# A change to a kernel

A Trainium2 kernel in raw Bass. Each change is traced through the code before it is run; then its result is given, and at the end why.

## The inputs

From the reference program:

~~~python
D_MODEL = 2048
BATCH = 1
SEQ = 256
DEPTH = 2
CHUNK = 64
N_MIXERS = 2
N_ATTN_LAYERS = (DEPTH + 1) // 2
N_GLA_LAYERS = DEPTH // 2
DIFF_HEAD_DIM = 128
DIFF_HEADS = D_MODEL // (2 * DIFF_HEAD_DIM)
Q_BLOCK = 128
GLA_HEADS = 4
GLA_KEY_DIM = D_MODEL // 2
GLA_VAL_DIM = D_MODEL
GLA_DK = GLA_KEY_DIM // GLA_HEADS
GLA_DV = GLA_VAL_DIM // GLA_HEADS
GLA_GATE_RANK = 16
GLA_GATE_TAU = 16.0
D_FF = 4 * D_MODEL
DN_ALPHA = (2.0 * DEPTH) ** 0.25
DN_BETA = (8.0 * DEPTH) ** -0.25
LN_EPS = 1e-5
RMS_EPS = 1e-6
kernel_name = "hybrid_diffattn_gla_deepnorm_encoder"
_drawn_inputs = setup_inputs
def setup_inputs(seed: int = 0) -> dict:
    key = jax.random.key(seed)
    ks = jax.random.split(key, 20)
    D = D_MODEL
    NA, NG = N_ATTN_LAYERS, N_GLA_LAYERS
    def nrm(k, shape, scale):
        return jax.random.normal(k, shape, jnp.float32) * scale
    x = nrm(ks[0], (BATCH, SEQ, D), 1.0)
    qk_cols = 4 * DIFF_HEADS * DIFF_HEAD_DIM
    v_cols = 2 * DIFF_HEADS * DIFF_HEAD_DIM
    attn_w_qkv = jnp.concatenate(
        [nrm(ks[1], (NA, D, qk_cols), D ** -0.5),
         nrm(ks[2], (NA, D, v_cols), D ** -0.5 * DN_BETA)], axis=-1)
    attn_w_o = nrm(ks[3], (NA, v_cols, D), v_cols ** -0.5 * DN_BETA)
    attn_lambda = nrm(ks[4], (NA, 4, DIFF_HEAD_DIM), 0.1)
    attn_subln = 1.0 + nrm(ks[5], (NA, 2 * DIFF_HEAD_DIM), 0.01)
    gla_w_in = jnp.concatenate(
        [nrm(ks[6], (NG, D, 2 * GLA_KEY_DIM), D ** -0.5),
         nrm(ks[7], (NG, D, GLA_VAL_DIM), D ** -0.5 * DN_BETA),
         nrm(ks[8], (NG, D, GLA_VAL_DIM), D ** -0.5),
         nrm(ks[9], (NG, D, GLA_GATE_RANK), D ** -0.5)], axis=-1)
    gla_w_gk2 = nrm(ks[10], (NG, GLA_GATE_RANK, GLA_KEY_DIM), GLA_GATE_RANK ** -0.5)
    gla_b_gk = nrm(ks[11], (NG, GLA_KEY_DIM), 0.01)
    gla_norm = 1.0 + nrm(ks[12], (NG, GLA_DV), 0.01)
    gla_w_o = nrm(ks[13], (NG, GLA_VAL_DIM, D), GLA_VAL_DIM ** -0.5 * DN_BETA)
    mlp_w1 = nrm(ks[14], (DEPTH, D, D_FF), D ** -0.5 * DN_BETA)
    mlp_w2 = nrm(ks[15], (DEPTH, D_FF, D), D_FF ** -0.5 * DN_BETA)
    ln_g = 1.0 + nrm(ks[16], (DEPTH, 2, D), 0.01)
    ln_b = nrm(ks[17], (DEPTH, 2, D), 0.01)
    return {"x": x,
            "attn_w_qkv": attn_w_qkv, "attn_w_o": attn_w_o,
            "attn_lambda": attn_lambda, "attn_subln": attn_subln,
            "gla_w_in": gla_w_in, "gla_w_gk2": gla_w_gk2, "gla_b_gk": gla_b_gk,
            "gla_norm": gla_norm, "gla_w_o": gla_w_o,
            "mlp_w1": mlp_w1, "mlp_w2": mlp_w2,
            "ln_g": ln_g, "ln_b": ln_b}
def setup_inputs(seed=0):
    import zlib
    import numpy as np
    out = dict(_drawn_inputs(seed))
    spreads = {}
    factors = {'attn_subln': 8.0, 'gla_b_gk': 8.0, 'gla_norm': 8.0, 'ln_g': 2.692, 'ln_b': 2.732}
    for name, (base, spread) in spreads.items():
        noise = np.random.default_rng([zlib.crc32(name.encode()), seed]).standard_normal(out[name].shape)
        drawn = base * np.exp(spread * noise) if base else spread * noise
        out[name] = __import__('jax').numpy.asarray(drawn.astype(out[name].dtype))
    for name, factor in factors.items():
        out[name] = (out[name] * factor).astype(out[name].dtype)
    return out
~~~

## The kernel

This version passes the check below. Parts that the changes do not touch are left out, as marked.

~~~python
import math
from contextlib import ExitStack
import concourse.bass as bass
from concourse import mybir
F32 = mybir.dt.float32
F32R = mybir.dt.float32r
ALU = mybir.AluOpType
ACT = mybir.ActivationFunctionType
P = 128
D = 2048
SEQ = 256
TB = SEQ // P
KT = D // P
COLS = 512
TILES = 4
KPT = KT // TILES
QUARTERS = D // COLS
DEPTH = 2
FF = 4 * D
CHUNKS = FF // D
# ... lines 21 to 32 left out
RANK = 16
TAU = 16.0
GLA_Q_SCALE = DK ** -0.5
# ... lines 36 to 59 stand in the diff
    ctx = ExitStack()
    with ctx:
        def sb(name, shape, dt=F32):
# ... lines 63 to 65 left out
        raw = sb("raw", [P, TILES, KPT, COLS])
        hi = sb("hi", [P, TILES, KPT, COLS], F32R)
        lo = sb("lo", [P, TILES, KPT, COLS], F32R)
        X = sb("X", [P, KT, 2, SEQ], F32R)
        res = sb("res", [P, TB, D])
# ... lines 71 to 73 left out
        F = nc.alloc_sbuf_tensor_at("F", [P, KT, 2, SEQ], F32R, offset=f_at)
# ... lines 75 to 83 left out
        ln_stats = sb("ln_stats", [P, TB, QUARTERS, 6])
# ... lines 85 to 137 left out
        ps = ctx.enter_context(nc.psum_tensor("ps", [P, 8, COLS], F32))
        x_loaded = [sem(f"x_loaded{q}") for q in range(QUARTERS)]
        raw_full = [sem(f"raw_full{j}") for j in range(TILES)]
# ... lines 141 to 148 left out
        hi_ready = sem("hi_ready")
        lo_ready = sem("lo_ready")
# ... lines 151 to 153 left out
        halves_added = sem("halves_added")
        res_added = sem("res_added")
        ln_dve = sem("ln_dve")
# ... lines 157 to 168 left out
        form_lo = sem("form_lo")
        w_summed = sem("w_summed")
# ... lines 171 to 225 left out
        w_2 = [mlp_w2[m].rearrange("(t p) n -> p t n", p=P) for m in range(DEPTH)]
        x_rows = x[0].rearrange("(t p) n -> p t n", p=P)
        out_rows = out[0].rearrange("(t p) n -> p t n", p=P)
        def blk(t):
            return slice(t * P, (t + 1) * P)
        def place(L, i):
            return (i % TB, i // TB) if L == 0 else (i // QUARTERS, i % QUARTERS)
        block = ctx.enter_context(nc.Block())
        @block.sync
        def _(sp):
            def load_group(g, w, col, row=0):
                for j in range(TILES):
# ... lines 238 to 252 stand in the diff
                for t in range(TB):
                    sp.dma_start(res[:, t, c], x_rows[:, t, c]).then_inc(x_loaded[q], 16)
                if q:
                    sp.dma_start(raw[:, q], w_qkv[:, KPT * q:KPT * (q + 1), 0:COLS]).then_inc(raw_full[q], 16)
            load_group(1, w_qkv, D)
            with sp.Fori(0, PAIRS - 1) as c:
                load_group(3 * c + 2, w_qkv, 2 * D + COLS * c)
                load_group(3 * c + 3, w_qkv, COLS * c + COLS)
                load_group(3 * c + 4, w_qkv, COLS * c + (D + COLS))
            load_group(3 * PAIRS - 1, w_qkv, 2 * D + COLS * (PAIRS - 1))
            with sp.Fori(0, QUARTERS) as q:
                load_group(q + G_WO, w_o, COLS * q)
            def load_mlp(m):
# ... lines 266 to 275 stand in the diff
            with sp.Fori(0, GLA_HEADS) as h:
                load_group(2 * h + G_VR, w_in, COLS * h + 2 * KEY)
                load_group(2 * h + (G_VR + 1), w_in, COLS * h + (2 * KEY + D))
            with sp.Fori(0, QUARTERS) as q:
                load_group(q + G_GWO, w_go, COLS * q)
            load_mlp(1)
            for i in range(TB * QUARTERS):
                t, q = place(4, i)
                c = slice(q * COLS, (q + 1) * COLS)
                sp.wait_ge(ln_quarter, 8 * 3 + i + 1)
                sp.dma_start(out_rows[:, t, c], res[:, t, c]).then_inc(out_stored, 16)
            sp.wait_ge(out_stored, 16 * TB * QUARTERS)
        @block.gpsimd
        def _(pool):
# ... lines 290 to 333 left out
            pool.wait_ge(w_used, 4 * (G_MLP[0] + STEP * (CHUNKS - 1) + 6))
# ... lines 335 to 378 left out
        def _(pe):
            def mm(o, w, m, start, stop):
                return pe.matmul(o, w, m, start=start, stop=stop)
            def rows_pass(g, t, acts, after=None):
                acc = ps[:, 4 * t, :]
                for j in range(TILES):
                    if t == 0:
                        pe.wait_ge(lo_ready, 4 * g + j + 1)
                    for k in range(KPT):
                        a = 4 * j + k
                        first, last = a == 0, a == KT - 1
                        mm(acc, acts[:, a, 0, blk(t)], hi[:, j, k, :], first, False)
                        mm(acc, acts[:, a, 0, blk(t)], lo[:, j, k, :], False, False)
                        m = mm(acc, acts[:, a, 1, blk(t)], hi[:, j, k, :], False, last)
                    if t == 1:
                        m.then_inc(w_used, 1)
                    elif j == TILES - 1:
                        m.then_inc(first_block_done, 1)
                    if after and (t, j) in after:
                        after[t, j]()
            def rows_late(g, acts, ready, bank_free, after=None):
                for t, tiles in ((0, (0, 1, 2)), (1, (0, 1, 2)), (0, (3,)), (1, (3,))):
                    for j in tiles:
# ... lines 402 to 406 left out
                        acc = ps[:, 4 * t, :]
# ... lines 408 to 444 left out
            def cols_by_block(g, L, after=None):
                turn = {(0, 1, 3): 4, (0, 3, 0): 5, (1, 0, 1): 6, (1, 1, 1): 7}
                for t in range(TB):
                    for j in range(TILES):
# ... lines 449 to 453 left out
                        for k in range(KPT):
                            a = 4 * j + k
                            for i in range(4):
                                acc = ps[:, i, :].rearrange("p (s t) -> p s t", s=2)
# ... lines 458 to 493 left out
            def scores(n, hp, c):
                pe.wait_ge(halves_added, 4 * c + 4)
# ... lines 496 to 507 left out
            def weigh_values(n, hp, c):
# ... lines 509 to 513 left out
                mm(o[:, SEQ:], mixedT[:, hp, blk(2)], v_rows[:, 1, col], False, True).then_inc(pv_done, 1)
# ... lines 515 to 524 left out
            def v_group(g, c):
                pe.wait_ge(halves_added, 4 * c + 2)
                rows_pass(g, 0, X, {(0, 1): lambda: scores(2 * c, 0, c)})
                pe.wait_ge(halves_added, 4 * c + 4)
# ... lines 529 to 550 left out
            def out_groups(g0, r0, n, acts):
                with pe.Fori(0, n) as q:
                    pe.wait_ge(res_added, 2 * q + (2 * r0 - 1))
                    rows_pass(q + g0, 0, acts)
                    pe.wait_ge(res_added, 2 * q + 2 * r0)
                    rows_pass(q + g0, 1, acts)
            def last_out_group(g, r, acts, L):
                pe.wait_ge(res_added, 2 * r - 1)
                rows_pass(g, 0, acts)
                pe.wait_ge(res_added, 2 * r)
                if L == 4:
                    rows_pass(g, 1, acts)
                    return
                rows_pass(g, 1, acts, {(1, 1): lambda: (turn_quarter(L, 0), turn_quarter(L, 1)),
# ... lines 565 to 579 stand in the diff
                def mm(o, w, m, first, last):
                    return pe.matmul(o, w, m, start=first, stop=last or not start, skip_group_check=not start)
                acc = ps[:, bank, :]
                pe.wait_ge(hi_ready, 4 * g + p + 1)
                for k in range(KPT):
                    a_hi, a_lo = stationary(k)
                    mm(acc, a_hi, hi[:, p % TILES, k, :], start and k == 0, False)
                    mm(acc, a_lo, hi[:, p % TILES, k, :], False, False)
                pe.wait_ge(lo_ready, 4 * g + p + 1)
                for k in range(KPT):
# ... lines 590 to 628 stand in the diff
                pe.wait_ge(res_added, 2 * r - 2)
                rows_pass(g, 0, F)
                pe.wait_ge(halves_added, 2 * n)
# ... lines 632 to 657 stand in the diff
            def gate_inputs():
                pe.wait_ge(x_lo, 24)
                pe.wait_ge(res_added, 2 * RES_GWO)
                z = ps[0:RANK, 4, :]
                for a in range(KT):
# ... lines 663 to 675 left out
            pe.wait_ge(res_added, 2 * RES_GWO - 1)
# ... lines 677 to 679 left out
            pe.wait_ge(halves_added, 2 * COLS_GLA + 2)
            cols_group(G_GLA + 2, 0, X)
            pe.wait_ge(halves_added, 2 * COLS_GLA + 4)
# ... lines 683 to 708 left out
            pe.wait_ge(halves_added, 2 * COLS_GLA + 6)
            rows_pass(G_VR, 0, X)
            pe.wait_ge(halves_added, 2 * COLS_GLA + 8)
# ... lines 712 to 726 left out
        def _(act):
            def split_hi(g, j, f=None):
                act.wait_ge(raw_full[j], 16 * (g if f is None else f) + 16)
                if not isinstance(g, int) or g:
                    act.wait_ge(w_used, 4 * g + j - 3)
                act.activation(hi[:, j], raw[:, j], ACT.Copy).then_inc(hi_ready, 1)
            def split_some(g, n, f=None):
                for j in range(n):
                    split_hi(g, j, f)
            def split_all(g, f=None):
                split_some(g, TILES, f)
# ... lines 738 to 757 left out
            for i in range(TB * QUARTERS):
                x_hi_quarter(0, i)
                if i == 1:
                    for k in range(KPT):
# ... lines 762 to 764 left out
                        else:
                            act.wait_ge(raw_full[0], 16)
                            act.activation(hi[:, 0, k], raw[:, 0, k], ACT.Copy).then_inc(hi_ready, 1)
# ... lines 768 to 833 left out
            split_hi(G_WO + 1, 0)
            o_hi_head(2 * c + 1, 1)
            for j in range(1, TILES):
                split_hi(G_WO + 1, j)
            with act.Fori(0, 2) as q:
                split_all(q + (G_WO + 2))
# ... lines 840 to 846 stand in the diff
                x_hi_quarter(L, 1)
                split_hi(g + 1, 2, f)
                x_hi_quarter(L, 2)
                x_hi_quarter(L, 3)
                split_hi(g + 1, 3, f)
# ... lines 852 to 862 stand in the diff
            def form_hi_of(f, at, count):
                act.wait_ge(form_summed, count)
                act.activation(forms[:, f, :, 0, :], form_raw[at], ACT.Copy).then_inc(form_hi, 1)
            def down_halves(g, n, e, k, u, first):
                act.wait_ge(w_used, 4 * g + 4)
                if not first:
# ... lines 869 to 874 left out
            def f_hi_of(e, k, fk):
                for s in range(2):
                    act.wait_ge(squared, k + (s + 1))
                    act.activation(F[:, fk + 2 * s:fk + 2 * s + 2, 0, :], hidden[e][:, 2 * s:2 * s + 2, :],
# ... lines 879 to 885 stand in the diff
                    split_hi(g + e + 1, 3, f + (e + 1))
                    f_hi_of(e % 2, k + 2 * e, 4 * e)
                    if e == 0:
                        form_hi_of(S3, 0, u + 1)
                    elif e == 1:
# ... lines 891 to 915 stand in the diff
                ch = CHUNKS - 1
# ... lines 917 to 927 stand in the diff
                                   ACT.Identity, bias=b_gk[:, i:i + 1])
            a.then_inc(gk_act, 1)
            act.wait_ge(gk_act, 1)
            act.activation(gk_tmp, gate, ACT.Abs).then_inc(gk_act, 1)
            act.wait_ge(gk_act, 2)
# ... lines 933 to 944 stand in the diff
                           to_last[:, :, 0::2, :], ACT.Exp, scale=1.0 / TAU).then_inc(decays_ready, 1)
            act.activation(Gf[:, :, G_R, CHUNK:P], to_last[:, :, 1, :], ACT.Exp, scale=1.0 / TAU
                           ).then_inc(decays_ready, 1)
            act.activation(chunk_decay[:, :, :],
                           cum.rearrange("p i (c t) -> p i c t", t=CHUNK)[:, :, 1:3, CHUNK - 1],
# ... lines 950 to 958 stand in the diff
                               ps[:, 5 + t, :].rearrange("p (e t) -> p e t", t=P), ACT.Copy).then_inc(go_hi, 1)
            def exp_r_block(h, t):
                act.wait_ge(*((first_block_done, 2 * h + (ROWS_VR + 2)) if t == 0
                              else (w_used, 8 * h + 4 * (G_VR + 2))))
                if t:
                    act.wait_ge(r_gated, 2 * h + t)
                act.activation(sig, ps[:, 4 * t, :], ACT.Exp, scale=-1.0).then_inc(exp_r, 1)
            def r_window(h, last=False):
# ... lines 967 to 1002 stand in the diff
        def _(dve):
            def split_lo(g, j):
                dve.wait_ge(hi_ready, 4 * g + j + 1)
                dve.tensor_tensor(lo[:, j], raw[:, j], hi[:, j].bitcast(F32), ALU.subtract).then_inc(lo_ready, 1)
            def split_some(g, n):
                for j in range(n):
                    split_lo(g, j)
            def split_all(g):
                split_some(g, TILES)
            def x_lo_quarter(L, i):
                t, q = place(L, i)
                dve.wait_ge(x_hi, 8 * L + i + 1)
                dve.tensor_tensor(X[:, 4 * q:4 * q + 4, 1, blk(t)],
                                  ps[:, LN_BANKS[i % 3], :].rearrange("p (b t) -> p b t", t=P),
                                  X[:, 4 * q:4 * q + 4, 0, blk(t)].bitcast(F32), ALU.subtract).then_inc(x_lo, 1)
            def add_residual(t, col, done):
                dve.wait_ge(*done)
                d = res[:, t, bass.ds(col, COLS)]
                dve.tensor_tensor(d, d, ps[:, 4 * t, :], ALU.add).then_inc(res_added, 1)
# ... lines 1022 to 1062 left out
            def o_lo_head(n, hp):
                dve.wait_ge(o_hi, n + 1)
                dve.tensor_tensor(F[:, bass.ds(2 * n, 2), 1, :],
                                  ps[:, 7 - 2 * hp, :].rearrange("p (e t) -> p e t", e=2),
                                  F[:, bass.ds(2 * n, 2), 0, :].bitcast(F32), ALU.subtract).then_inc(o_lo, 1)
            def add_halves(n, par, dst, scale=None):
                for s in range(2):
# ... lines 1070 to 1072 left out
                    if scale is None:
                        dve.tensor_tensor(dst[:, 2 * s:2 * s + 2, :], left, qk_half, ALU.add).then_inc(halves_added, 1)
                    else:
                        dve.scalar_tensor_tensor(out=dst[:, 2 * s:2 * s + 2, :], in0=left, scalar=scale, in1=qk_half,
                                                 op0=ALU.mult, op1=ALU.add).then_inc(halves_added, 1)
# ... lines 1078 to 1133 left out
            def out_window(g, q, r, rows, with_stats, static=False, late=False, split=0):
                if late:
                    for j in range(split, TILES - 1):
                        split_lo(g + 1, j)
                add_residual(0, COLS * q, (first_block_done, rows + 1))
                if with_stats:
                    stats_of(0, q, r, static)
                if late:
                    split_lo(g + 1, 3)
                else:
                    split_all(g + 1)
                add_residual(1, COLS * q, (w_used, 4 * g + 4))
                if with_stats:
                    stats_of(1, q, r, static)
            LN_STEPS = 2 * QUARTERS + TB * (1 + QUARTERS)
            def ln_start(L, t):
                at = ln_at(L, t)
# ... lines 1151 to 1156 left out
            def centre(L, t, q):
                c = slice(q * COLS, (q + 1) * COLS)
                dve.scalar_tensor_tensor(out=res[:, t, c], in0=res[:, t, c], scalar=ln_mean_var[:, t, 0:1],
                                         in1=ln_gb[:, 0, c], op0=ALU.subtract, op1=ALU.mult).then_inc(ln_dve, 1)
            def scale(L, t, q):
# ... lines 1162 to 1164 left out
                dve.wait_ge(ln_dve, ln_at(L, t) + 2 + q)
# ... lines 1166 to 1169 left out
            def ln_window(g, r, rows, L):
                q = QUARTERS - 1
                add_residual(0, COLS * q, (first_block_done, rows + 1))
                stats_of(0, q, r, True)
                ln_start(L, 0)
                for f, i in ((centre, 0), (centre, 1), (scale, 0), (centre, 2), (scale, 1), (centre, 3), (scale, 2),
                             (scale, 3)):
                    f(L, 0, i)
                if L < 4:
                    x_lo_quarter(L, 0)
                    x_lo_quarter(L, 1)
                    split_lo(g + 1, 0)
                    x_lo_quarter(L, 2)
                add_residual(1, COLS * q, (w_used, 4 * g + 4))
                stats_of(1, q, r, True)
                ln_start(L, 1)
                for i in range(QUARTERS):
                    centre(L, 1, i)
                    scale(L, 1, i)
                    if L < 4:
                        x_lo_quarter(L, 3 + i)
                        if i > 1:
                            split_lo(g + 1, i - 1)
                if L < 4:
                    x_lo_quarter(L, 7)
                    split_lo(g + 1, 3)
# ... lines 1196 to 1200 left out
            def quarter_lo(g, p, j):
                dve.wait_ge(hi_ready, 4 * g + p + 1)
                dve.tensor_tensor(lo[:, p % TILES], raw[:, j], hi[:, p % TILES].bitcast(F32), ALU.subtract
                                  ).then_inc(lo_ready, 2 if p == PRODUCTS - 1 else 1)
            def w_sum(j, k):
                dve.tensor_tensor(raw[:, j], raw[:, j], raw[:, k], ALU.add).then_inc(w_summed, 1)
            def form_lo_of(f, at, count):
                dve.wait_ge(form_hi, count)
                dve.tensor_tensor(forms[:, f, :, 1, :], form_raw[at], forms[:, f, :, 0, :].bitcast(F32), ALU.subtract
                                  ).then_inc(form_lo, 1)
            def add_part(t, col, bank, used, op=ALU.add):
                dve.wait_ge(w_used, used)
                d = res[:, t, col * COLS:(col + 1) * COLS]
                dve.tensor_tensor(d, d, ps[:, bank, :], op).then_inc(res_added, 1)
            def add_halves(copied, e):
                for s in range(2):
                    dve.wait_ge(half_copied, 2 * copied + (s + 1))
                    h = hidden[e][:, 2 * s:2 * s + 2, :]
                    dve.tensor_tensor(h, ps[:, 4 * e + 2 * s:4 * e + 2 * s + 2, 0:SEQ], h, ALU.add
                                      ).then_inc(halves_added, 1)
            def square(n, e):
                for s in range(2):
                    dve.wait_ge(halves_added, 2 * n + (s + 1))
# ... lines 1224 to 1226 left out
            def f_lo_of(e, k, fk):
                for s in range(2):
                    dve.wait_ge(f_hi, k + (s + 1))
# ... lines 1230 to 1238 stand in the diff
                    add_halves(n + e, e % 2)
                    square(n + e, e % 2)
                    if e == 0:
                        dve.wait_ge(squared, k + 2)
                        dve.tensor_tensor(form_raw[0], a[:, :, blk(0)], a[:, :, blk(1)], ALU.subtract
# ... lines 1244 to 1253 left out
                    if e == 0:
                        form_lo_of(S3, 0, u + 1)
                    elif e == 1:
                        form_lo_of(S1, 1, u + 2)
                        dve.wait_ge(form_lo, u + 2)
                        dve.tensor_tensor(form_raw[1], form_raw[0], b[:, :, blk(0)], ALU.add
# ... lines 1260 to 1286 stand in the diff
                split_lo(g + 6, 1)
# ... lines 1288 to 1318 stand in the diff
            dve.wait_ge(z_half_copied, 1)
            dve.tensor_tensor(zT[0:RANK, :], ps[0:RANK, 4, 0:SEQ], z_half[0:RANK, :], ALU.add).then_inc(zT_ready, 1)
            split_lo(G_GLA + 1, 2)
            dve.wait_ge(gk_act, 4)
            dve.scalar_tensor_tensor(out=gate, in0=gate, scalar=0.0, in1=gk_tmp, op0=ALU.min, op1=ALU.subtract
# ... lines 1324 to 1332 left out
            dve.tensor_tensor(to_last, cc[:, :, 0:3, CHUNK - 1:CHUNK].to_broadcast([P, GLA_HEADS * DKT, 3, CHUNK]),
                              cc[:, :, 0:3, :], ALU.subtract).then_inc(to_last_ready, 1)
            def gla_q(u):
# ... lines 1336 to 1338 left out
                for s in range(2):
                    dve.wait_ge(half_copied, 2 * n + s + 1)
                    b = 4 * (u % 2) + 2 * s
                    dve.tensor_tensor(gla_qk[:, s], ps[:, b:b + 2, 0:SEQ], gla_half[:, s], ALU.add
                                      ).then_inc(halves_added, 1)
                dve.wait_ge(decays_ready, 1)
                for s in range(2):
                    dve.wait_ge(halves_added, 2 * n + s + 1)
# ... lines 1347 to 1349 left out
            def gla_k_sums(u):
# ... lines 1351 to 1354 left out
                for s in range(2):
                    dve.wait_ge(half_copied, 2 * n + s + 1)
                    b = 4 * (u % 2) + 2 * s
                    dve.tensor_tensor(gla_qk[:, s], ps[:, b:b + 2, 0:SEQ], gla_half[:, s], ALU.add
                                      ).then_inc(halves_added, 1)
            def gla_k(u):
                n = COLS_GLA + 2 + u
                dve.wait_ge(decays_ready, 5)
                for s in range(2):
                    h = 2 * u + s
                    step = 8 * h
                    dve.wait_ge(halves_added, 2 * n + s + 1)
# ... lines 1367 to 1467 left out
~~~

## The check

Each version is built for the chip and then run in the instruction-level simulator with its race detector on. The run must end, and the outputs must be finite and agree with the reference within bounds. A version can fail by a data race, a semaphore race, a deadlock, NaN or inf, wrong values, a read of memory that it has not written, or a refusal by the build. The simulator fills memory that was never written with NaN and refuses most reads of bytes that still belong to an earlier tile.

## Change 1, to the kernel above

~~~diff
--- before.py
+++ after.py
@@ -36,24 +36,28 @@
 ALPHA = (2.0 * DEPTH) ** 0.25
 LN_EPS = 1e-5
 RMS_EPS = 1e-6
-STEP = 9
+STEP = 10
+MLP_STEPS = STEP * CHUNKS - 1
 G_WO = 3 * PAIRS
 G_MLP = [G_WO + QUARTERS, 0]
-G_GLA = G_MLP[0] + STEP * CHUNKS
+G_GLA = G_MLP[0] + MLP_STEPS
 G_VR = G_GLA + 4
 G_GWO = G_VR + 2 * GLA_HEADS
 G_MLP[1] = G_GWO + QUARTERS
 COLS_MLP = [2 * PAIRS, 2 * PAIRS + 4 * CHUNKS + 4]
 COLS_GLA = 2 * PAIRS + 4 * CHUNKS
-RES_MLP = [QUARTERS, 2 * QUARTERS + 6 * CHUNKS]
-RES_GWO = QUARTERS + 6 * CHUNKS
+RES_MLP = [QUARTERS, 2 * QUARTERS + 8 * CHUNKS - 2]
+RES_GWO = QUARTERS + 8 * CHUNKS - 2
 ROWS_WO = PAIRS
 ROWS_MLP = [ROWS_WO + QUARTERS, 0]
-ROWS_VR = ROWS_MLP[0] + 2 * CHUNKS
+ROWS_VR = ROWS_MLP[0] + 2
 ROWS_GWO = ROWS_VR + 2 * GLA_HEADS
 ROWS_MLP[1] = ROWS_GWO + QUARTERS
 S1, S2, S3, S4 = range(4)
 PRODUCTS = 7
+FORMED = [0, 4 * CHUNKS]
+SUMMED = [0, 8 * CHUNKS - 4]
+UNITS = [0, 2 * CHUNKS - 1]
 LN_BANKS = (5, 6, 7)
 def build(nc, x, attn_w_qkv, attn_w_o, attn_lambda, attn_subln, gla_w_in, gla_w_gk2, gla_b_gk,
           gla_norm, gla_w_o, mlp_w1, mlp_w2, ln_g, ln_b, out):
@@ -238,15 +242,15 @@
                     sp.wait_ge(lo_ready, 4 * g + j - 3)
                     sp.dma_start(raw[:, j], w[:, bass.ds(row + KPT * j, KPT), bass.ds(col, COLS)]
                                  ).then_inc(raw_full[j], 16)
-            def load_quarters(g, w, row):
+            def load_quarters(g, w, row, q):
                 for j, (k, n) in enumerate(((0, 0), (0, 1), (1, 1), (1, 0))):
                     sp.wait_ge(lo_ready, 4 * g + j - 3)
-                    sp.dma_start(raw[:, j], w[:, bass.ds(row + KPT * k, KPT), n * COLS:(n + 1) * COLS]
+                    sp.dma_start(raw[:, j], w[:, bass.ds(row + KPT * k, KPT), (q + n) * COLS:(q + n + 1) * COLS]
                                  ).then_inc(raw_full[j], 16)
-            def load_rest(g, w, row):
+            def load_rest(g, w, row, q):
                 for j, (n, k) in enumerate(((0, 2), (0, 3), (1, 2), (1, 3))):
                     sp.wait_ge(lo_ready, 4 * g - (3, 3, 2, 0)[j])
-                    sp.dma_start(raw[:, j], w[:, bass.ds(row + KPT * k, KPT), n * COLS:(n + 1) * COLS]
+                    sp.dma_start(raw[:, j], w[:, bass.ds(row + KPT * k, KPT), (q + n) * COLS:(q + n + 1) * COLS]
                                  ).then_inc(raw_full[j], 16)
             for q in range(QUARTERS):
                 c = slice(q * COLS, (q + 1) * COLS)
@@ -266,10 +270,14 @@
                 for ch in range(CHUNKS):
                     with sp.Fori(0, QUARTERS) as q:
                         load_group(STEP * ch + q + G_MLP[m], w_1[m], D * ch + COLS * q)
-                    load_quarters(STEP * ch + (G_MLP[m] + 4), w_2[m], KT * ch)
-                    load_rest(STEP * ch + (G_MLP[m] + 6), w_2[m], KT * ch)
-                    with sp.Fori(2, QUARTERS) as q:
-                        load_group(STEP * ch + q + (G_MLP[m] + 5), w_2[m], COLS * q, KT * ch)
+                    load_quarters(STEP * ch + (G_MLP[m] + 4), w_2[m], KT * ch, 0)
+                    load_rest(STEP * ch + (G_MLP[m] + 6), w_2[m], KT * ch, 0)
+                    if ch < CHUNKS - 1:
+                        load_quarters(STEP * ch + (G_MLP[m] + 7), w_2[m], KT * ch, 2)
+                        load_rest(STEP * ch + (G_MLP[m] + 9), w_2[m], KT * ch, 2)
+                    else:
+                        with sp.Fori(2, QUARTERS) as q:
+                            load_group(STEP * ch + q + (G_MLP[m] + 5), w_2[m], COLS * q, KT * ch)
             load_mlp(0)
             with sp.Fori(0, 4) as q:
                 load_group(q + G_GLA, w_in, COLS * q)
@@ -565,15 +573,15 @@
                                        (1, 2): lambda: turn_quarter(L, 2), (1, 3): lambda: turn_quarter(L, 3)})
             out_groups(G_WO + 1, 1, QUARTERS - 2, F)
             last_out_group(G_WO + 3, 3, F, 1)
-            def up_pair(m, L, g, n, r, first):
-                pe.wait_ge(res_added, 2 * r - 1)
+            def up_pair(m, L, g, n, low, high, first):
+                pe.wait_ge(res_added, low)
                 pe.wait_ge(halves_added, 2 * n - 2)
                 if first:
                     cols_by_block(g, L)
                     pe.wait_ge(x_lo, 8 * L + 8)
                 else:
                     cols_group(g, 0, X)
-                pe.wait_ge(res_added, 2 * r)
+                pe.wait_ge(res_added, high)
                 pe.wait_ge(halves_added, 2 * n)
                 cols_group(g + 1, 1, X)
             def product(g, p, bank, stationary, start, stop):
@@ -590,39 +598,42 @@
                     a_hi, a_lo = stationary(k)
                     m = mm(acc, a_hi, lo[:, p % TILES, k, :], False, stop and k == KPT - 1)
                 m.then_inc(w_used, 2 if p == PRODUCTS - 1 else 1)
-            def first_pair(m, ch, g, n, r):
+            def fast_pair(m, ch, g, n, b, reads):
                 def plain(k0, t):
                     return lambda k: (F[:, k0 + k, 0, blk(t)], F[:, k0 + k, 1, blk(t)])
                 def form(f):
                     return lambda k: (forms[:, f, k, 0, :], forms[:, f, k, 1, :])
-                u = 4 * ch + 4 * CHUNKS * m
-                pe.wait_ge(halves_added, 2 * n - 2)
+                pe.wait_ge(halves_added, 2 * n - 2 if b == 0 else 2 * n)
                 pe.wait_ge(f_lo, 8 * ch + (32 * m + 4))
-                product(g, 0, 0, plain(0, 0), True, True)
-                pe.wait_ge(form_lo, u + 4)
-                product(g, 1, 1, form(S1), True, True)
-                pe.wait_ge(res_added, 2 * r + 1)
-                product(g, 2, 0, form(S2), False, True)
-                product(g, 3, 3, plain(KPT, 0), True, True)
-                pe.wait_ge(res_added, 2 * r + 3)
-                product(g, 4, 0, form(S3), False, True)
-                pe.wait_ge(res_added, 2 * r + 2)
-                product(g, 5, 1, form(S4), False, True)
-                pe.wait_ge(res_added, 2 * r + 4)
-                product(g, 6, 0, plain(KPT, 1), False, True)
+                product(g, 0, b, plain(0, 0), True, True)
+                pe.wait_ge(form_lo, 4 * ch + (FORMED[m] + 4))
+                product(g, 1, b + 1, form(S1), True, True)
+                pe.wait_ge(res_added, reads + 1)
+                product(g, 2, b, form(S2), False, True)
+                product(g, 3, b + 3, plain(KPT, 0), True, True)
+                pe.wait_ge(res_added, reads + 2)
+                product(g, 4, b, form(S3), False, True)
+                pe.wait_ge(res_added, reads + 3)
+                product(g, 5, b + 1, form(S4), False, True)
+                pe.wait_ge(res_added, reads + 4)
+                product(g, 6, b, plain(KPT, 1), False, True)
                 for p, (c, j) in enumerate(((0, 2), (0, 3), (1, 2), (1, 3))):
-                    pe.wait_ge(lo_ready, 4 * g + 8 + p + 1)
+                    pe.wait_ge(hi_ready, 4 * g + 8 + p + 1)
                     pe.wait_ge(f_lo, 8 * ch + (32 * m + 2 * j + 2))
                     for t in range(TB):
-                        acc = ps[:, ((3, 0), (1, 2))[c][t], :]
+                        acc = ps[:, b + ((3, 0), (1, 2))[c][t], :]
                         for k in range(KPT):
                             a = 4 * j + k
                             first = c == 1 and t == 1 and p == 2 and k == 0
                             pe.matmul(acc, F[:, a, 0, blk(t)], hi[:, p, k, :], start=first, stop=True,
                                       skip_group_check=not first)
-                            pe.matmul(acc, F[:, a, 0, blk(t)], lo[:, p, k, :], start=False, stop=True,
+                            pe.matmul(acc, F[:, a, 1, blk(t)], hi[:, p, k, :], start=False, stop=True,
                                       skip_group_check=True)
-                            e = pe.matmul(acc, F[:, a, 1, blk(t)], hi[:, p, k, :], start=False, stop=True,
+                    pe.wait_ge(lo_ready, 4 * g + 8 + p + 1)
+                    for t in range(TB):
+                        acc = ps[:, b + ((3, 0), (1, 2))[c][t], :]
+                        for k in range(KPT):
+                            e = pe.matmul(acc, F[:, 4 * j + k, 0, blk(t)], lo[:, p, k, :], start=False, stop=True,
                                           skip_group_check=True)
                     e.then_inc(w_used, 1)
             def third_group(g, n, r):
@@ -632,26 +643,21 @@
                 rows_pass(g, 1, F)
             def mlp(m, L):
                 g0, n0, r0 = G_MLP[m], COLS_MLP[m], RES_MLP[m]
-                up_pair(m, L, g0, n0, r0, True)
-                up_pair(m, L, g0 + 2, n0 + 2, r0, False)
-                first_pair(m, 0, g0 + 4, n0 + 4, r0)
-                third_group(g0 + 7, n0 + 4, r0 + 4)
-                out_groups(g0 + 8, r0 + 5, 1, F)
+                up_pair(m, L, g0, n0, 2 * r0 - 1, 2 * r0, True)
+                up_pair(m, L, g0 + 2, n0 + 2, 2 * r0, 2 * r0, False)
+                fast_pair(m, 0, g0 + 4, n0 + 4, 0, 2 * r0)
+                fast_pair(m, 0, g0 + 7, n0 + 4, 4, 2 * r0 + 6)
                 with pe.Fori(1, CHUNKS - 1) as ch:
-                    g, n, r = STEP * ch + g0, 4 * ch + n0, 6 * ch + r0
                     with pe.Fori(0, 2) as p:
-                        up_pair(m, L, STEP * ch + 2 * p + g0, 4 * ch + 2 * p + n0, r, False)
-                    first_pair(m, ch, STEP * ch + (g0 + 4), 4 * ch + (n0 + 4), r)
-                    third_group(STEP * ch + (g0 + 7), 4 * ch + (n0 + 4), 6 * ch + (r0 + 4))
-                    pe.wait_ge(res_added, 12 * ch + (2 * r0 + 9))
-                    rows_pass(STEP * ch + (g0 + 8), 0, F)
-                    pe.wait_ge(res_added, 12 * ch + (2 * r0 + 10))
-                    rows_pass(STEP * ch + (g0 + 8), 1, F)
+                        up_pair(m, L, STEP * ch + 2 * p + g0, 4 * ch + 2 * p + n0, 16 * ch + (2 * r0 - 4),
+                                16 * ch + 2 * r0, False)
+                    fast_pair(m, ch, STEP * ch + (g0 + 4), 4 * ch + (n0 + 4), 0, 16 * ch + 2 * r0)
+                    fast_pair(m, ch, STEP * ch + (g0 + 7), 4 * ch + (n0 + 4), 4, 16 * ch + (2 * r0 + 6))
                 ch = CHUNKS - 1
-                g, n, r = g0 + STEP * ch, n0 + 4 * ch, r0 + 6 * ch
+                g, n, r = g0 + STEP * ch, n0 + 4 * ch, r0 + 8 * ch
                 with pe.Fori(0, 2) as p:
-                    up_pair(m, L, 2 * p + g, 2 * p + n, r, False)
-                first_pair(m, ch, g + 4, n + 4, r)
+                    up_pair(m, L, 2 * p + g, 2 * p + n, 2 * r - 4, 2 * r, False)
+                fast_pair(m, ch, g + 4, n + 4, 0, 2 * r)
                 third_group(g + 7, n + 4, r + 4)
                 last_out_group(g + 8, r + 5, F, L + 1)
             mlp(0, 1)
@@ -840,7 +846,7 @@
             def ln_window(g, L):
                 if L == 4:
                     return
-                f = g + 1 if L == 1 else g + (1 - CHUNKS)
+                f = g + 1 if L == 1 else g + (1 - UNITS[1])
                 split_hi(g + 1, 0, f)
                 split_hi(g + 1, 1, f)
                 x_hi_quarter(L, 0)
@@ -852,11 +858,11 @@
                 for i in range(QUARTERS, TB * QUARTERS):
                     x_hi_quarter(L, i)
             ln_window(G_WO + 3, 1)
-            def quarter_hi(g, p, j, f, u):
+            def quarter_hi(g, p, j, f, w):
                 if p in (0, 3, 5):
                     act.wait_ge(raw_full[j], 16 * f + 16)
                 else:
-                    act.wait_ge(w_summed, u + {1: 1, 2: 3, 4: 2, 6: 4}[p])
+                    act.wait_ge(w_summed, w + {1: 1, 2: 3, 4: 2, 6: 4}[p])
                 act.wait_ge(w_used, 4 * g + p - 3)
                 act.activation(hi[:, p % TILES], raw[:, j], ACT.Copy
                                ).then_inc(hi_ready, 2 if p == PRODUCTS - 1 else 1)
@@ -879,7 +885,8 @@
                                    ACT.Copy).then_inc(f_hi, 1)
             def chunk(m, ch, g, f, n, first, last):
                 k = 8 * ch + 32 * m
-                u = 4 * ch + 4 * CHUNKS * m
+                u = 4 * ch + FORMED[m]
+                w = 8 * ch + SUMMED[m]
                 for e in range(3):
                     split_some(g + e + 1, 3, f + (e + 1))
                     down_halves(g + e, n + e, e % 2, k + 2 * e, u + 3 if e == 2 else None, first and e < 2)
@@ -891,25 +898,24 @@
                         form_hi_of(S1, 1, u + 2)
                         form_hi_of(S2, 0, u + 3)
                         form_hi_of(S4, 1, u + 4)
-                quarter_hi(g + 4, 0, 0, f + 4, u)
-                quarter_hi(g + 4, 1, 0, f + 4, u)
-                quarter_hi(g + 4, 2, 0, f + 4, u)
-                quarter_hi(g + 4, 3, 3, f + 4, u)
-                quarter_hi(g + 4, 4, 1, f + 4, u)
-                quarter_hi(g + 4, 5, 2, f + 4, u)
-                quarter_hi(g + 4, 6, 3, f + 4, u)
+                for p, j in ((0, 0), (1, 0), (2, 0), (3, 3), (4, 1), (5, 2), (6, 3)):
+                    quarter_hi(g + 4, p, j, f + 4, w)
                 down_halves(g + 3, n + 3, 1, k + 6, u + 4, False)
                 split_some(g + 6, 2, f + 5)
                 f_hi_of(1, k + 6, 12)
                 split_hi(g + 6, 2, f + 5)
                 split_hi(g + 6, 3, f + 5)
-                split_all(g + 7, f + 6)
-                split_all(g + 8, f + 7)
-                if not last:
-                    split_all(g + 9, f + 8)
+                if last:
+                    split_all(g + 7, f + 6)
+                    split_all(g + 8, f + 7)
+                else:
+                    for p, j in ((0, 0), (1, 0), (2, 0), (3, 3), (4, 1), (5, 2), (6, 3)):
+                        quarter_hi(g + 7, p, j, f + 6, w + 4)
+                    split_all(g + 9, f + 7)
+                    split_all(g + 10, f + 8)
             def mlp(m, L):
                 g0, n0 = G_MLP[m], COLS_MLP[m]
-                f0 = g0 - CHUNKS * m
+                f0 = g0 - UNITS[m]
                 chunk(m, 0, g0, f0, n0, m == 0, False)
                 with act.Fori(1, CHUNKS - 1) as ch:
                     chunk(m, ch, STEP * ch + g0, 2 * QUARTERS * ch + f0, 4 * ch + n0, False, False)
@@ -917,11 +923,11 @@
                 chunk(m, ch, g0 + STEP * ch, f0 + 2 * QUARTERS * ch, n0 + 4 * ch, False, True)
                 ln_window(g0 + STEP * ch + 8, L + 1)
             mlp(0, 1)
-            split_hi(G_GLA + 1, 0, G_GLA + 1 - CHUNKS)
-            split_hi(G_GLA + 1, 1, G_GLA + 1 - CHUNKS)
+            split_hi(G_GLA + 1, 0, G_GLA + 1 - UNITS[1])
+            split_hi(G_GLA + 1, 1, G_GLA + 1 - UNITS[1])
             act.wait_ge(z_done, 1)
             act.activation(z_half[0:RANK, :], ps[0:RANK, 4, SEQ:], ACT.Copy).then_inc(z_half_copied, 1)
-            split_hi(G_GLA + 1, 2, G_GLA + 1 - CHUNKS)
+            split_hi(G_GLA + 1, 2, G_GLA + 1 - UNITS[1])
             act.wait_ge(gk_done, 1)
             for i in range(KEY // P):
                 a = act.activation(gate[:, i, :], ps[:, 4 + i // 2, (i % 2) * SEQ:(i % 2 + 1) * SEQ],
@@ -933,12 +939,12 @@
             act.activation(gk_tmp, gk_tmp, ACT.Exp, scale=-1.0).then_inc(gk_act, 1)
             act.wait_ge(gk_act, 3)
             act.activation(gk_tmp, gk_tmp, ACT.Ln, bias=1.0).then_inc(gk_act, 1)
-            split_hi(G_GLA + 1, 3, G_GLA + 1 - CHUNKS)
+            split_hi(G_GLA + 1, 3, G_GLA + 1 - UNITS[1])
             act.wait_ge(scanned, 8)
             Gf = G[:, :, :, :, :].rearrange("p h e k t -> p (h e) k t")
             act.activation(Gf[:, :, G_QD, :], cum, ACT.Exp, scale=1.0 / TAU).then_inc(decays_ready, 1)
             copy_halves(G_GLA, COLS_GLA, 0, gla_half)
-            split_some(G_GLA + 2, 3, G_GLA + 2 - CHUNKS)
+            split_some(G_GLA + 2, 3, G_GLA + 2 - UNITS[1])
             act.activation(Gf[:, :, G_KI, :], cum, ACT.Exp, scale=-1.0 / TAU).then_inc(decays_ready, 1)
             act.wait_ge(to_last_ready, 1)
             act.activation(Gf[:, :, G_D, :].rearrange("p i (b c t) -> p i b c t", b=2, c=2)[:, :, :, 0, :],
@@ -950,9 +956,9 @@
                            ACT.Exp, scale=1.0 / TAU).then_inc(decays_ready, 1)
             for u in range(1, 4):
                 if u > 1:
-                    split_some(G_GLA + 1 + u, 3, G_GLA + 1 + u - CHUNKS)
+                    split_some(G_GLA + 1 + u, 3, G_GLA + 1 + u - UNITS[1])
                 copy_halves(G_GLA + u, COLS_GLA + u, u % 2, gla_half)
-                split_hi(G_GLA + 1 + u, 3, G_GLA + 1 + u - CHUNKS)
+                split_hi(G_GLA + 1 + u, 3, G_GLA + 1 + u - UNITS[1])
             def o_hi_gla(h, t):
                 act.wait_ge(go_turned, 2 * h + t + 1)
                 act.activation(F[:, bass.ds(4 * h, 4), 0, blk(t)],
@@ -967,36 +973,36 @@
                 act.wait_ge(pairs_done, h + 1)
                 act.activation(pairT, ps[:, 1, 0:384], ACT.Copy).then_inc(pairs_copied, 1)
                 exp_r_block(h, 0)
-                split_hi(2 * h + (G_VR + 2), 0, 2 * h + (G_VR + 2 - CHUNKS))
+                split_hi(2 * h + (G_VR + 2), 0, 2 * h + (G_VR + 2 - UNITS[1]))
                 act.wait_ge(go_done, h + 1)
                 for t in range(TB):
                     act.activation(gla_o[:, t, :], ps[:, 2 + t, :], ACT.Square,
                                    accum_out=sq_sum[:, 0, t:t + 1]).then_inc(gsq_done, 1)
-                split_hi(2 * h + (G_VR + 2), 1, 2 * h + (G_VR + 2 - CHUNKS))
-                split_hi(2 * h + (G_VR + 2), 2, 2 * h + (G_VR + 2 - CHUNKS))
+                split_hi(2 * h + (G_VR + 2), 1, 2 * h + (G_VR + 2 - UNITS[1]))
+                split_hi(2 * h + (G_VR + 2), 2, 2 * h + (G_VR + 2 - UNITS[1]))
                 if last:
                     exp_r_block(h, 1)
-                split_hi(2 * h + (G_VR + 2), 3, 2 * h + (G_VR + 2 - CHUNKS))
+                split_hi(2 * h + (G_VR + 2), 3, 2 * h + (G_VR + 2 - UNITS[1]))
                 if not last:
                     exp_r_block(h, 1)
             act.wait_ge(key_step, 8 * GLA_HEADS)
             copy_v(0, (first_block_done, ROWS_VR + 1), gla_v[:, 0, :])
-            split_all(G_VR + 1, G_VR + 1 - CHUNKS)
+            split_all(G_VR + 1, G_VR + 1 - UNITS[1])
             copy_v(1, (w_used, 4 * G_VR + 4), gla_v[:, 1, :])
             with act.Fori(0, GLA_HEADS - 1) as h:
                 r_window(h)
                 o_hi_gla(h, 0)
                 o_hi_gla(h, 1)
                 copy_v(0, (first_block_done, 2 * h + (ROWS_VR + 3)), gla_v[:, 0, :])
-                split_all(2 * h + (G_VR + 3), 2 * h + (G_VR + 3 - CHUNKS))
+                split_all(2 * h + (G_VR + 3), 2 * h + (G_VR + 3 - UNITS[1]))
                 copy_v(1, (w_used, 8 * h + 4 * (G_VR + 3)), gla_v[:, 1, :])
             h = GLA_HEADS - 1
             r_window(h, True)
             o_hi_gla(h, 0)
             o_hi_gla(h, 1)
-            split_all(G_GWO + 1, G_GWO + 1 - CHUNKS)
+            split_all(G_GWO + 1, G_GWO + 1 - UNITS[1])
             with act.Fori(0, 2) as q:
-                split_all(q + (G_GWO + 2), q + (G_GWO + 2 - CHUNKS))
+                split_all(q + (G_GWO + 2), q + (G_GWO + 2 - UNITS[1]))
             ln_window(G_GWO + 3, 3)
             mlp(1, 3)
         @block.vector
@@ -1230,9 +1236,39 @@
                     dve.tensor_tensor(F[:, fk + 2 * s:fk + 2 * s + 2, 1, :], hidden[e][:, 2 * s:2 * s + 2, :],
                                       F[:, fk + 2 * s:fk + 2 * s + 2, 0, :].bitcast(F32), ALU.subtract
                                       ).then_inc(f_lo, 1)
+            def quarter_sums(s, f, between=None):
+                quarter_lo(s, 0, 0)
+                dve.wait_ge(raw_full[1], 16 * f + 16)
+                w_sum(0, 1)
+                dve.wait_ge(raw_full[2], 16 * f + 16)
+                w_sum(1, 2)
+                quarter_lo(s, 1, 0)
+                w_sum(0, 2)
+                if between:
+                    between()
+                quarter_lo(s, 2, 0)
+            def fast_adds(s, reads, b, q):
+                add_part(0, q, b, 4 * s + 1)
+                quarter_lo(s, 3, 3)
+                w_sum(3, 0)
+                add_part(0, q + 1, b, 4 * s + 3, ALU.subtract)
+                quarter_lo(s, 4, 1)
+                add_part(1, q + 1, b + 1, 4 * s + 2)
+                quarter_lo(s, 5, 2)
+                dve.wait_ge(res_added, reads + 3)
+                add_part(1, q + 1, b, 4 * s + 5, ALU.subtract)
+                quarter_lo(s, 6, 3)
+            def first_adds(s, reads, b, q):
+                dve.wait_ge(res_added, reads + 4)
+                add_part(0, q, b + 3, 4 * s + 10)
+                add_part(1, q, b, 4 * s + 10)
+            def second_adds(s, reads, b, q):
+                dve.wait_ge(res_added, reads)
+                add_part(0, q + 1, b + 1, 4 * s + 12)
+                add_part(1, q + 1, b + 2, 4 * s + 12)
             def chunk(m, ch, g, f, n, r, w, first, last):
                 k = 8 * ch + 32 * m
-                u = 4 * ch + 4 * CHUNKS * m
+                u = 4 * ch + FORMED[m]
                 a, b = hidden
                 for e in range(3):
                     split_some(g + e + 1, 3)
@@ -1260,27 +1296,10 @@
                                           ).then_inc(form_summed, 1)
                         form_lo_of(S2, 0, u + 3)
                         form_lo_of(S4, 1, u + 4)
-                s = g + 4
-                quarter_lo(s, 0, 0)
-                dve.wait_ge(raw_full[1], 16 * f + 80)
-                w_sum(0, 1)
-                dve.wait_ge(raw_full[2], 16 * f + 80)
-                w_sum(1, 2)
-                quarter_lo(s, 1, 0)
-                w_sum(0, 2)
-                quarter_lo(s, 2, 0)
-                quarter_lo(s, 3, 3)
+                quarter_sums(g + 4, f + 4)
                 if first:
                     dve.wait_ge(res_scaled, 16 * (m + 1))
-                add_part(0, 0, 0, 4 * s + 1)
-                w_sum(3, 0)
-                quarter_lo(s, 4, 1)
-                add_part(1, 1, 1, 4 * s + 2)
-                add_part(0, 1, 0, 4 * s + 3, ALU.subtract)
-                quarter_lo(s, 5, 2)
-                quarter_lo(s, 6, 3)
-                dve.wait_ge(res_added, 2 * r + 2)
-                add_part(1, 1, 0, 4 * s + 5, ALU.subtract)
+                fast_adds(g + 4, 2 * r, 0, 0)
                 add_halves(n + 3, 1)
                 split_lo(g + 6, 0)
                 square(n + 3, 1)
@@ -1288,31 +1307,40 @@
                 f_lo_of(1, k + 6, 12)
                 split_lo(g + 6, 2)
                 split_lo(g + 6, 3)
+                if not last:
+                    quarter_sums(g + 7, f + 6, lambda: first_adds(g + 4, 2 * r, 0, 0))
+                    fast_adds(g + 7, 2 * r + 6, 4, 2)
+                    split_lo(g + 9, 0)
+                    second_adds(g + 4, 2 * r + 4, 0, 0)
+                    split_lo(g + 9, 1)
+                    split_lo(g + 9, 2)
+                    split_lo(g + 9, 3)
+                    split_lo(g + 10, 0)
+                    first_adds(g + 7, 2 * r + 6, 4, 2)
+                    split_lo(g + 10, 1)
+                    split_lo(g + 10, 2)
+                    second_adds(g + 7, 2 * r + 10, 4, 2)
+                    split_lo(g + 10, 3)
+                    return
                 split_lo(g + 7, 0)
-                dve.wait_ge(res_added, 2 * r + 4)
-                add_part(0, 0, 3, 4 * s + 10)
-                add_part(1, 0, 0, 4 * s + 10)
+                first_adds(g + 4, 2 * r, 0, 0)
                 split_lo(g + 7, 1)
                 split_lo(g + 7, 2)
-                add_part(0, 1, 1, 4 * s + 12)
-                add_part(1, 1, 2, 4 * s + 12)
-                if last:
-                    for t, q, at in ((0, 0, 5), (1, 0, 6), (0, 1, 7), (1, 1, 8)):
-                        dve.wait_ge(res_added, 2 * r + at)
-                        dve.bn_stats(ln_stats[:, t, q, :], res[:, t, q * COLS:(q + 1) * COLS]).then_inc(ln_dve, 1)
+                second_adds(g + 4, 2 * r + 4, 0, 0)
+                for t, q, at in ((0, 0, 5), (1, 0, 6), (0, 1, 7), (1, 1, 8)):
+                    dve.wait_ge(res_added, 2 * r + at)
+                    dve.bn_stats(ln_stats[:, t, q, :], res[:, t, q * COLS:(q + 1) * COLS]).then_inc(ln_dve, 1)
                 split_lo(g + 7, 3)
-                out_window(g + 7, 2, r + 4, w, last, True)
-                if not last:
-                    out_window(g + 8, 3, r + 5, w + 1, False)
+                out_window(g + 7, 2, r + 4, w, True, True)
             def mlp(m, L):
                 g0, n0, r0, w0 = G_MLP[m], COLS_MLP[m], RES_MLP[m], ROWS_MLP[m]
-                f0 = g0 - CHUNKS * m
+                f0 = g0 - UNITS[m]
                 chunk(m, 0, g0, f0, n0, r0, w0, True, False)
                 with dve.Fori(1, CHUNKS - 1) as ch:
-                    chunk(m, ch, STEP * ch + g0, 2 * QUARTERS * ch + f0, 4 * ch + n0, 6 * ch + r0, 2 * ch + w0, False, False)
+                    chunk(m, ch, STEP * ch + g0, 2 * QUARTERS * ch + f0, 4 * ch + n0, 8 * ch + r0, w0, False, False)
                 ch = CHUNKS - 1
-                chunk(m, ch, g0 + STEP * ch, f0 + 2 * QUARTERS * ch, n0 + 4 * ch, r0 + 6 * ch, w0 + 2 * ch, False, True)
-                ln_window(g0 + STEP * ch + 8, r0 + 6 * ch + 5, w0 + 2 * ch + 1, L + 1)
+                chunk(m, ch, g0 + STEP * ch, f0 + 2 * QUARTERS * ch, n0 + 4 * ch, r0 + 8 * ch, w0, False, True)
+                ln_window(g0 + STEP * ch + 8, r0 + 8 * ch + 5, w0 + 1, L + 1)
             mlp(0, 1)
             split_lo(G_GLA + 1, 0)
             split_lo(G_GLA + 1, 1)
~~~

### Trace

1. The hunks in order.
- Constants: STEP becomes 10. MLP_STEPS, FORMED, SUMMED and UNITS are new; RES_*, ROWS_VR and G_GLA move.
- SP: both quarter loaders take a column quarter `q`. Chunks before the last load two quarter/rest sets.
- PE: `up_pair` takes two `res_added` thresholds. `fast_pair` has bank base `b` and count `reads`; its tail runs the hi products before the lo products.
- ACT: `quarter_hi` takes `w`, a second unit runs at g+7, and the raw offsets use UNITS.
- DVE: `quarter_sums`, `fast_adds`, `first_adds` and `second_adds` are new, run twice per non-last chunk.

2. Do the totals match? A fast unit raises w_used, hi_ready and lo_ready by 8 (seven products, the last by 2), then by 4: three groups. A non-last chunk has 4+3+3=10 groups and the last has 4+3+2=9. Four chunks give 39, which is MLP_STEPS. Raw loads are 8 per chunk, 32 in all, so the lag is 7, which is `UNITS[1]`. w_summed: 8·3+4=28=SUMMED[1]. form_lo: 16=FORMED[1]. res_added: 16·3+12=60=2·(8·4−2). first_block_done rises only in the last chunk, by 2, matching ROWS_VR and the constant `w0`.

3. Raw offsets. A chunk uses f..f+3 for up, f+4 quarters, f+5 rest, f+6 quarters, f+7 rest; the next starts at f+8=`2 * QUARTERS * ch`. ACT uses f+6 for `quarter_hi` at g+7, f+7 for g+9 and f+8 for g+10, which is the next chunk's first group. In the last chunk of mlp(0), g0+39 pairs with f0+32, the same lag as `g + (1 - UNITS[1])`. Agreed.

4. Can SP overwrite raw too early? Let s be the quarter group. `load_rest(s+2)` waits lo_ready 4s+5, 4s+5, 4s+6, 4s+8. raw[0]'s last reader is `w_sum(3, 0)`, issued before `quarter_lo(s, 4, 1)`, whose increment makes 4s+5; VectorE is in order. raw[1] is last read by that same instruction, raw[2] by p=5 (4s+6), and raw[3] by p=6 (4s+8). Second quarters at s+3 wait 4(s+3)+j−3, i.e. `split_lo(g+6, j)` completed. The next chunk's slot 0 waits for `split_lo(g+9, 0)`. Closed by those counts.

5. Same-engine read-after-write among the sums: the DRAIN does not make it safe by the Trainium skill's VectorE page. `w_sum(0, 2)` reads raw[0] from `w_sum(0, 1)`; between them `quarter_lo(s, 1, 0)` waits hi_ready, which ACT raises after w_summed w+1. `w_sum(3, 0)` reads raw[0] from w_sum(0,2); `quarter_lo(s, 2, 0)` waited through w_summed w+3. p=4 needs w+2 and p=6 needs w+4, the order of the increments. raw[3] arrival is covered by p=3's hi_ready. The second unit has `w + 4`, and the next chunk 8·ch. Ordered.

6. The reordered adds. In a unit: read 1 (0,q) bank b after product 0; read 2 (0,q+1) bank b after product 2; read 3 (1,q+1) bank b+1 after product 1; read 4 (1,q+1) bank b after product 4. PE: product 2 waits reads+1 and product 4 (bank b) waits reads+2. Product 5 (bank b+1) waits reads+3 and product 6 waits reads+4. Each matches its bank's reader. Read 4 follows read 3 on the same res block, closed by `dve.wait_ge(res_added, reads + 3)`. The swap of the former +2 and +3 was carried into both engines.

7. Numbers for a non-last chunk, base R=2r: fast unit one 1–4, first_adds 5–6, fast unit two 7–10, second_adds(one) 11–12, first_adds(two) 13–14, second_adds(two) 15–16. Unit two's reads is R+6, correct. `second_adds(g + 4, 2 * r + 4)` waits R+4, covering blocks (0,1) and (1,1). `first_adds(g+7, 2r+6)` waits R+10 and covers (0,2); the last one also waits R+10, covering (0,3),(1,3). For ch=1, low is 16+2r0−4, i.e. 12 of chunk 0's 16: exactly all banks 0–3 reads. high is 16+2r0: all of banks 4–7. ch=2 and ch=3 (`2 * r - 4`) repeat this.

8. Bank entry. Unit one's banks 0–3 held up group 2; `2 * n - 2` covers its halves. Unit two's 4–7 held group 3; it waits 2n, which `add_halves(n + 3, 1)` raises before `quarter_sums(g + 7...)`. Tail banks: c=0 uses b+3 and b, c=1 uses b+1 and b+2. first_adds read b+3 and b after 4s+10 and second_adds read b+1 and b+2 after 4s+12. Meanwhile PE is on the other banks. No collision.

9. Accumulation bits. b, b+1 and b+3 open with first_mm at products 0, 1 and 3; b+2 opens at p=2,k=0,t=1, still the first matmul there because the hi loop precedes the lo loop. Products 2, 4, 5 and 6 accumulate. The tail's three terms are hi·hi, act-lo·hi and act-hi·lo: each once. w_used rises once per p, after both t. The hi read is covered by hi_ready and the lo read by lo_ready.

10. Deadlock, unit two with s2=g+7. DVE's quarter_lo 0–2 need hi with w_used 4s2−3..4s2−1, tail products p0–p2 of unit one; their lo (g+6) and f_lo were issued earlier on DVE. The inserted first_adds need tail p1, likewise available. Read 1 needs product 0: lo 1 ready, halves done. quarter_lo 3 needs tail p3. Read 2 needs product 2: lo 3 and read 1 available. quarter_lo 4 needs product 0; read 3 needs product 1; quarter_lo 5 the same. Read 4 needs product 4: lo 5 and read 2. `split_lo(g+9, 0)` needs w_used 4s2+5. `(g+9, 2)` and `(g+9, 3)` need product 6, after read 4 and quarter_lo 6. `(g+10, 0)` needs tail p0, first_adds tail p1, and second_adds tail p3 with lo (g+9,3) already issued. ACT's order is the same sequence. Progress holds.

11. Unit one's read 1 now precedes quarter_lo 3 only as before; ACT's p=6 needs product 2, needing read 1 and form_lo, both issued earlier. Fine. The `res_scaled` wait now also holds quarter_lo 4's predecessors back; the pool lines that raise it are left out, so that side is not checked.

12. F and forms live longer. Next-chunk overwriting passes through `act.wait_ge(w_used, 4 * g + 4)` in `down_halves` for the new chunk's group, and matmuls complete in order, so unit two has finished.

13. Last chunk: adds 1–4, 5–6, 7–8; bn_stats wait R+5..R+8 in the matching order. third_group waits 2(r+4)−2=R+6, after bank 0's final read. last_out_group waits R+9 and R+10. RES_GWO gives 4+30, so 68 matches 8+60. The pool wait at 4·(g+6) still lands after the last unit's products.

14. Weighing: no fault is found in the printed lines. The riskiest new access is the next chunk's up group writing banks 0–3 while unit two is still being read; `16 * ch + (2 * r0 - 4)` closes it. Residual risk lies in unprinted helpers and pool lines. The forecast is a pass.

Verdict before the run: it passes the check (chance of passing: 88 in 100).

### Result

The version passed the check. It also gave the right result on a Trainium2 chip.

## Why change 1 passed

A near version deadlocked:

~~~text
DeadlockException: Deadlock detected!
simulate(): machine quiescent with 37 timeline(s) still parked — deadlock:
  core 0 I-1138: parked on SemWait { wait: SyncWait { sync_type: semaphore, id: 120, ant_name: Some("w_used"), wait_mode: sem_ge_imm, wait_value: Some(208), wait_reg: None }, receive_overhead_ns: 8 }
  core 0 I-12084: parked on SemWait { wait: SyncWait { sync_type: semaphore, id: 124, ant_name: Some("res_added"), wait_mode: sem_ge_imm, wait_value: Some(22), wait_reg: None }, receive_overhead_ns: 11 }
[cut]
~~~

From that version to this one:

~~~diff
--- before.py
+++ after.py
@@ -1312,13 +1312,13 @@
                     fast_adds(g + 7, 2 * r + 6, 4, 2)
                     split_lo(g + 9, 0)
-                    second_adds(g + 4, 2 * r + 10, 0, 0)
+                    second_adds(g + 4, 2 * r + 4, 0, 0)
                     split_lo(g + 9, 1)
                     split_lo(g + 9, 2)
                     split_lo(g + 9, 3)
                     split_lo(g + 10, 0)
-                    first_adds(g + 7, 2 * r + 10, 4, 2)
+                    first_adds(g + 7, 2 * r + 6, 4, 2)
                     split_lo(g + 10, 1)
                     split_lo(g + 10, 2)
-                    second_adds(g + 7, 2 * r + 14, 4, 2)
+                    second_adds(g + 7, 2 * r + 10, 4, 2)
                     split_lo(g + 10, 3)
                     return
~~~

The place most easily broken is VectorE's waits on its own `res_added` increments. In a non-last chunk with base 2r, `fast_adds` brings the count to 2r+4, the first unit's `first_adds` to 2r+6, the second `fast_adds` to 2r+10, and `second_adds(g + 4, 2 * r + 4, 0, 0)` to 2r+12. The next call, `first_adds(g + 7, 2 * r + 6, 4, 2)`, waits for `reads + 4`, which is 2r+10 and already issued.

The near version passed `2 * r + 10`, so the same wait asked for 2r+14 when only 2r+12 had been issued. The missing increments come from later instructions of the same in-order queue. In chunk 0 of the first MLP, r is `QUARTERS` = 4, so the threshold is 8+14 = 22, the printed `res_added` value; at most 20 can arrive. I-12084 is therefore likely this wait. I-1138, on `w_used` 208, is likely the Pool's wait on `4 * (G_MLP[0] + STEP * (CHUNKS - 1) + 6)`: with `G_MLP[0]` = 16 it is 4·52, a later victim. That 16 needs `PAIRS` = 4, whose line is left out.

The near `second_adds` with `2 * r + 10` could still proceed. The rule, that a queue cannot pass a wait met only by its own later work, follows from the code and agrees with the message.

The trace in hindsight. The forecast was right. Step 7 decided it: its running totals 1–16 and "`first_adds(g+7, 2r+6)` waits R+10" are the numbers that show the near version's R+14 to be out of reach at that wait. Step 10 took the DVE queue's order for the other semaphores.

Step 11 is false in "Unit one's read 1 now precedes quarter_lo 3 only as before". Before the change `quarter_lo(s, 3, 3)` stood ahead of `add_part(0, 0, 0, 4 * s + 1)`; now `fast_adds` issues the add first. It stays live because that add needs product 0 and, in the first chunk, the `res_scaled` count, neither of which waits for `quarter_lo(s, 3, 3)`.

Step 14 ranked the bank handover as riskiest, rather than the waits checked in step 7. Step 11 left the Pool side of `res_scaled` open and step 14 the unprinted helpers; the simulator pass and the right chip result settle both for the runs made.

To carry over. When adds are reordered or interleaved between two units on one engine, list the running semaphore count at each of that engine's waits on its own increments, including offsets hidden in helpers such as `reads + 4`, and check that each threshold is no more than what has been issued before it.
